# A change to a kernel

A Trainium2 kernel in raw Bass. Each change is traced through the code before it is run; then its result is given, and at the end why.

## The inputs

From the reference program:

~~~python
D_MODEL = 2048
BATCH = 1
SEQ = 256
DEPTH = 2
PLE_DIM = 256
EPS = 1e-6
RW_HEAD_DIM = 64
RW_WIDTH = D_MODEL // 4
RW_HEADS = RW_WIDTH // RW_HEAD_DIM
RW_DECAY_RANK = 32
RW_AAA_RANK = 32
RW_GATE_RANK = 96
RW_LN_EPS = 64e-5
RW_COLS = 3 * RW_WIDTH + RW_DECAY_RANK + RW_AAA_RANK + RW_GATE_RANK
GD_HEAD_DIM = 128
GD_WIDTH = 3 * D_MODEL // 8
GD_HEADS = GD_WIDTH // GD_HEAD_DIM
GD_CONV = 5
GD_CHUNK = 64
GD_COLS = 4 * GD_WIDTH + 4 * GD_HEADS
ML_V_DIM = 128
ML_QK_DIM = 64
ML_WIDTH = D_MODEL - RW_WIDTH - GD_WIDTH
ML_HEADS = ML_WIDTH // ML_V_DIM
ML_CHUNK = 64
ML_GATE_CAP = 15.0
ML_COLS = 2 * ML_HEADS * ML_QK_DIM + 2 * ML_WIDTH + 4 * ML_HEADS
N_IN = RW_COLS + GD_COLS + ML_COLS
D_FF = 11 * D_MODEL // 4
FFN_CONV = 3
kernel_name = "hybrid_rwkv7_gdn_mlstm_encoder"
~~~

The reference program's inputs, by name, type and shape:

~~~text
x: float32 [1, 256, 2048]
p: float32 [2, 1, 256, 256]
norm_mix: float32 [2, 2048]
w_in: float32 [2, 2048, 7120]
rw_shift_mu: float32 [2, 2, 1696]
rw_w0: float32 [2, 2, 512]
rw_w2: float32 [2, 2, 32, 512]
rw_a0: float32 [2, 2, 512]
rw_a2: float32 [2, 2, 32, 512]
rw_g2: float32 [2, 96, 512]
rw_k_k: float32 [2, 512]
rw_k_a: float32 [2, 512]
rw_r_k: float32 [2, 8, 64]
rw_ln_g: float32 [2, 512]
rw_ln_b: float32 [2, 512]
gd_conv_w: float32 [2, 5, 2304]
gd_a_log: float32 [2, 2, 6]
gd_dt_bias: float32 [2, 2, 6]
gd_norm_g: float32 [2, 128]
ml_i_bias: float32 [2, 2, 6]
ml_f_bias: float32 [2, 2, 6]
ml_norm_g: float32 [2, 768]
w_out: float32 [2, 2048, 2048]
norm_ffn: float32 [2, 2048]
w_up: float32 [2, 2048, 11264]
ffn_conv_w: float32 [2, 3, 11264]
ffn_conv_b: float32 [2, 11264]
w_down: float32 [2, 5632, 2048]
norm_ple: float32 [2, 2048]
w_ple_gate: float32 [2, 2048, 2048]
w_ple_proj: float32 [2, 256, 2048]
norm_final: float32 [2048]
~~~

## The kernel

This version passes the check below. Parts that the changes do not touch are left out, as marked.

~~~python
from contextlib import ExitStack
import math
import concourse.bass as bass
from concourse import mybir
from concourse.bass import ds
F32 = mybir.dt.float32
F32R = mybir.dt.float32r
BF16 = mybir.dt.bfloat16
I16 = mybir.dt.int16
ALU = mybir.AluOpType
ACT = mybir.ActivationFunctionType
AX_X = mybir.AxisListType.X
# ... lines 13 to 15 left out
ML_GATE_CAP = 15.0
KAPPA = math.exp(-0.5)
def trunk(nc, x, p, norm_mix, w_in, rw_shift_mu, rw_w0, rw_w2, rw_a0, rw_a2, rw_g2, rw_k_k, rw_k_a,
# ... lines 19 to 26 left out
    RC = RW // P
    RD, RG = rw_w2.shape[2], rw_g2.shape[1]
    GH = gd_a_log.shape[2]
    GW = GH * P
    MH = ml_i_bias.shape[2]
    MW = MH * P
    GP, MP = GH // 2, MH // 2
    TAPS, FTAPS = gd_conv_w.shape[1], ffn_conv_w.shape[1]
    FF = w_down.shape[1]
    FT = FF // P
    PLE = p.shape[3]
    assert NT == 2 and GP == MP and rw_a2.shape[2] == RD and 2 * RD <= 64 and GH % 2 == 0 and MH % 2 == 0
# ... lines 39 to 43 left out
    MT_C0 = MQ_C0 + MH * P
    GT_W, MT_W = GW + 4 * GH, 2 * MW + 4 * MH
# ... lines 46 to 50 left out
    blocks += [("mlq", b, MQ_C0 + 3 * P * b, [P] * 3) for b in range(MH // 3)]
# ... lines 52 to 85 left out
    with ExitStack() as ctx:
# ... lines 87 to 124 left out
        epsb = sb("epsb", [P, 4])
# ... lines 126 to 132 left out
        st = sb("st", [P, 4, 4])
# ... lines 134 to 137 left out
        gy = sb("gy", [P, 2, NT, 4 * MH])
        mgates = sb("mgates", [P, 3, NT, 2 * MH])
# ... lines 140 to 145 left out
        zwords = RC * 3 * T + 2 * T + 3 * GH * T + NT * GT_W + MH * T + NT * MT_W
# ... lines 147 to 177 left out
        zmq = zpart(MH * T).rearrange("p (c t) -> p c t", t=T)
# ... lines 179 to 192 left out
        mrow = [cs[d][0:MH, 0:T] for d in range(2)]
# ... lines 194 to 205 left out
        NAMES = """consts masks h_in rows_in mixp_in pin_in proj_in nf_in mixp_free w2_in mln_in
# ... lines 207 to 210 left out
            rw_u rw_uf rw_state rw_s0 rw_pv2 rw_rf2 rw_u2 rw_uf2 rw_y rw_yc rw_var rw_rstd rw_done
# ... lines 212 to 214 left out
            ml_x ml_tanh ml_f ml_ln ml_g ml_rt ml_rows ml_back ml_backc ml_expm ml_sig ml_in ml_sc ml_mb ml_arg ml_d
# ... lines 216 to 218 left out
        S = {n: sem(n) for n in NAMES}
# ... lines 220 to 252 left out
        def row_pieces():
            for name, src, n in ROW_SRC:
                r, done = rows[name], 0
                while done < n:
                    k = min(n - done, P - (r + done) % P)
                    yield done, (r + done) // P, (r + done) % P, k, src
                    done += k
        ROWS_TOTAL = 16 * len(list(row_pieces()))
        def mixer_params(L):
# ... lines 262 to 264 left out
            for i, src in enumerate((gd_dt_bias, gd_a_log, ml_i_bias, ml_f_bias)):
                yield gpar[:, i, :], src[L].rearrange("d h -> (d h)").partition_broadcast(P)
# ... lines 267 to 288 left out
        def _(sp):
            for t in range(NT):
                sp.dma_start(H[:, t, :], x[0, t * P:(t + 1) * P, :]).then_inc(S["h_in"], 16)
            def load(slot, src, w, n, behind=None):
# ... lines 293 to 295 left out
                sp.dma_start(ring[:, slot % RING, :, 0:w], src).then_inc(S[f"landed{slot % RING}"], 16)
            def load_rows(layer, pieces):
                for r, tile, p0, k, src in pieces:
                    a = src(layer)[r:r + k, :]
# ... lines 300 to 307 left out
            with sp.Fori(0, DEPTH) as L:
                base = sp.snap(L * SL)
                gated = sp.snap(L * NU + (NU + 1))
                for i, b in enumerate(blocks):
                    if i == 1:
                        sp.wait_ge(S["mixp_free"], L + 1)
                        for dst, src in mixer_params(L):
                            sp.dma_start(dst, src).then_inc(S["mixp_in"], 16)
# ... lines 316 to 362 left out
        def _(pool):
            def sel(dst, src, op, base, pattern, cm, fill=0.0):
                return pool.affine_select(out=dst, in_=src, compare_op=op, fill=fill, base=base,
                                          pattern=pattern, channel_multiplier=cm)
            for dst, v in ((ones[:], 1.0), (one_h[:], 1.0), (ident[:], 0.0), (headones[:], 0.0), (prow, 0.0),
                           (epsb[:, 0:1], EPS), (epsb[:, 1:2], RW_LN_EPS), (epsb[:, 2:3], 1.0)):
# ... lines 369 to 406 left out
            with pool.Fori(0, DEPTH) as L:
# ... lines 408 to 448 left out
                def rw_out(c, n):
                    cols = slice(c * P, (c + 1) * P)
                    y2 = OL[:, 0:2, :]
                    pool.wait_ge(S["rw_rstd"], n + 1)
                    pool.tensor_tensor(o4, o4, bc(st[:, 2, :], 64), ALU.mult)
# ... lines 454 to 534 left out
        def _(pe):
# ... lines 536 to 670 left out
            for L in range(DEPTH):
# ... lines 672 to 742 left out
                def gate_sums():
                    pe.wait_ge(S["gd_gl"], L + 1)
                    for d in range(2):
                        for t in range(NT):
                            mm(ps[5][:, 2 * GH * t + GH * d:2 * GH * t + GH * d + GH], incl[d][:],
                               gates[:, 0, t, GH * d:GH * d + GH], True, True)
                    for t in range(NT):
                        last = mm(ps[5][:, 64 + 2 * GH * t:64 + 2 * GH * (t + 1)], ones[:], gates[:, 0, t, :], True, True)
                    last.then_inc(S["gd_cum"], 1)
                def rw_pair(c, more):
                    n = pe.snap(L * RC + c)
                    n2 = pe.snap(n * 2)
                    n4 = pe.snap(n * 4)
                    n8 = pe.snap(n * 8)
                    m2 = pe.snap(L * (2 * (RC + GP)) + c * 2)
                    ar, vt = ARC[c % 2], Vm[c % 2]
                    def output_scores():
                        if c:
                            pe.wait_ge(S["rw_yc"], n)
                        for d in range(2):
                            pe.wait_ge(S["rw_scc"], n8 + (d + 3))
                            for h in range(2):
                                for t in range(NT):
                                    hp = slice(64 * h, 64 * h + 64)
                                    last = mm(ps[4 * d + 1 + 2 * h][:, T * (1 - h) + t * P:T * (1 - h) + (t + 1) * P], KB[d][hp, 1, t * P:(t + 1) * P],
                                              ar[d][hp, t, 1, :], True, True)
                            last.then_inc(S["rw_sc"], 1)
                    def keys_turned():
                        for d in range(2):
                            pe.wait_ge(S["rw_scc"], n8 + (d + 5))
                            F = FIRST[d]
                            for j in range(2):
                                last = turn(ps[4 * d + 3][:, T + j * P:T + (j + 1) * P], KB[d][:, j, F * P:(F + 1) * P])
                            last.then_inc(S["rw_sc"], 1)
                        if more:
                            rw_norms(c + 1, n + 1)
                    def second_scores():
                        rw_scores(c, 1)
                        pe.wait_ge(S["rw_scc"], n8 + 1)
                    def early_values():
                        pe.wait_ge(S["rw_scc"], n8 + 8)
                        pe.wait_ge(S["rw_vtc"], n + 1)
                        pe.wait_ge(S["rw_masked"], n4 + 2)
                        if more:
                            pe.wait_ge(S["rw_rn"], n + 2)
                            pe.wait_ge(S["rw_vtc"], n + 2)
                        for d in range(2):
                            F = FIRST[d]
# ... lines 791 to 799 stand in the diff
                    inside = {(lv, phase, 0): keep_quarters_busy for lv in range(2, LEV - 1) for phase in "xt"}
                    inside[2, "x", 0] = busy_beside_keys
                    for phase in "xt":
                        inside[LEV - 1, phase, 0] = lambda: keep_quarters_busy(1)
                    inside[0, "x", 1] = lambda: rw_scores(c, 0)
                    inside[0, "t", 0] = second_scores
                    inside[0, "t", 1] = lambda: pe.wait_ge(S["rw_scc"], n8 + 2)
                    invert(m2, lambda d, j: scores[d][:, 2, j, :], hooks, inside)
                    for d in range(2):
                        F = FIRST[d]
                        inverted(m2, d)
                        pe.wait_ge(S["rw_rf"], n2 + (d + 1))
                        for h in range(2):
                            last = mm(ps[4 * d][:, P * h:P * h + P], TT[d][:, 2 * h + F, :], rf[d][:, 0, :], True, True)
                        last.then_inc(S["rw_u"], 1)
                    keep_busy()
                    keep_busy()
                    if not more:
                        pe.wait_ge(S["gd_cumc"], L + 1)
                    for d in range(2):
                        F = FIRST[d]
                        pe.wait_ge(S["rw_uf"], n2 + (d + 1))
                        mm(ps[4 * d + 1][:, 0:P], KBt[d][:, 0, :], vt[:, F, :], True, False)
                        mm(ps[4 * d + 1][:, 0:P], KBt[d][:, 1, :], uf[d][:, 0, :], False, True).then_inc(S["rw_state"], 1)
                    keep_busy()
                    keep_busy()
                    for d in range(2):
                        B = 1 - FIRST[d]
                        pe.wait_ge(S["rw_s0"], n2 + (d + 1))
                        mm(own(ps[4 * d + 2][:, 0:T]), ar[d][:, B, 0, :], S0[d][:, 0, :], True, False)
                        for h in range(2):
                            last = mm(ps[4 * d + 2][:, P * h:P * h + P], scores[d][:, 0, 2 * h + B, :], vt[:, B, :], False, h == 1)
                        last.then_inc(S["rw_pv2"], 1)
                    keep_busy()
                    keep_busy()
                    for d in range(2):
                        B = 1 - FIRST[d]
                        pe.wait_ge(S["rw_rf2"], n2 + (d + 1))
                        for h in range(2):
                            last = mm(ps[4 * d][:, T + P * h:T + P * h + P], TT[d][:, 2 * h + B, :], rf[d][:, 1, :], True, True)
                        last.then_inc(S["rw_u2"], 1)
                    keep_busy()
                    keep_busy()
                    for d in range(2):
                        pe.wait_ge(S["rw_uf2"], n2 + (d + 1))
                    if more:
# ... lines 846 to 865 left out
                pe.wait_ge(S["ml_g"], L + 1)
                for j in range(2):
                    for d in range(2):
                        for t in range(NT):
                            last = turn(ps[(1, 6)[j]][0:MH, d * T + t * P:d * T + (t + 1) * P],
                                        gy[:, 0, t, 2 * MH * j + MH * d:2 * MH * j + MH * d + MH])
                last.then_inc(S["ml_rt"], 1)
                mh = slice(0, MH)
                def ml_pair(n, n2, stage):
                    if stage == 1:
                        pe.wait_ge(S["ml_in"], n + 1)
                        for d in range(2):
                            for h in range(2):
                                last = mm(ps[4 * d + 3][:, h * T:(h + 1) * T], small[mh, 8 + h:9 + h].to_broadcast([MH, P]),
# ... lines 880 to 903 left out
                def ml_back():
                    pe.wait_ge(S["ml_rows"], L + 1)
                    for j, rowt in enumerate((TN[0], TT[0])):
                        rr = mono(rowt[0:MH, :, :], 4)
                        for d in range(2):
                            for t in range(NT):
                                q = (4 * j + 2 * d + t) * MH
                                last = mm(ps[6][:, q:q + MH], rr[:, d * T + t * P:d * T + (t + 1) * P], ident[0:MH, 0:MH], True, True)
# ... lines 912 to 1113 left out
        def _(act):
            act.wait_ge(S["consts"], 1)
            def a(o_, i_, f, **kw):
                return act.activation(o_, i_, f, **kw)
# ... lines 1118 to 1125 left out
            def rms(q):
# ... lines 1127 to 1130 left out
                return a(small[:, 2:2 + NT], small[:, 0:NT], ACT.Sqrt, scale=1.0 / D, bias=epsb[:, 0:1])\
                    .then_inc(S["rms_ready"], 1)
            def ready_logs():
                act.preload_act_table_set("natural_log")
            def ready_exps():
                act.preload_act_table_set("exp_and_others")
            def rsqrt(o_, i_, scale, bias):
                a(o_, i_, ACT.Ln, scale=scale, bias=bias)
                act.drain()
                return a(o_, o_, ACT.Exp, scale=-0.5)
            def rw_keys(c):
                kc = rows["k_k"] + c
                a(ch[:, 1, :], zrw[:, c + RC, :], ACT.Copy, scale=par[:, kc:kc + 1])
                act.drain()
                a(ch[:, 2, :], ch[:, 1, :], ACT.Square).then_inc(S["rw_sq"], 1)
            def rw_factors(c):
                for d in range(2):
                    last = a(ch[:, 5 - 5 * d, :], swa[c][:, 1, d, :], ACT.Identity,
                      scale=par[:, rows["k_a"] + c:rows["k_a"] + c + 1], bias=k_a1[:, c:c + 1])
                return last
            def rw_norms(c, n, logs, exps, banks=(1, 5)):
                if logs:
                    act.wait_ge(S["rw_ssq"], n + 1)
                    a(ch[:, 3, :], ps[banks[0]][:, 0:T], ACT.Ln, bias=epsb[:, 0:1])
                    if c > 1:
                        act.wait_ge(S["rw_var"], n - 1)
                        a(st[:, 2, :], st[:, 1, :], ACT.Ln, scale=1.0 / 64, bias=epsb[:, 1:2])
                    ready_exps()
                if exps:
                    act.drain()
                    a(ch[:, 3, :], ch[:, 3, :], ACT.Exp, scale=-0.5)
                    if c > 1:
                        a(st[:, 2, :], st[:, 2, :], ACT.Exp, scale=-0.5).then_inc(S["rw_rstd"], 1)
                    rc = rows["r_k"] + c
                    a(ch[:, 2, :], zrw[:, c, :], ACT.Copy, scale=par[:, rc:rc + 1])
# ... lines 1166 to 1170 left out
            def rw_decays(c, n2, d):
                act.wait_ge(S["rw_cs"], n2 + (d + 1))
                for t in range(NT):
                    a(ew[d][:, 1, t * P:(t + 1) * P], up_to[d][:, t, :], ACT.Exp, scale=KAPPA, bias=mid[d][:, 5 + t:6 + t])
                act.drain()
                for t in range(NT):
                    a(sums[d][:, t, :], sums[d][:, t, :], ACT.Exp, scale=-KAPPA, bias=mid[d][:, t:t + 1])
                a(mid[d][:, 3 + c % 2:4 + c % 2], mid[d][:, 2:3], ACT.Exp, scale=-1.0)
                act.drain()
                a(third(ew[d][:, 2, :], 2), ahead_of[d], ACT.Copy, scale=-1.0).then_inc(S["rw_exp"], 1)
# ... lines 1181 to 1212 left out
            def turned_hi(psum_sem, hi_sem, q8, row=None, groups=range(4), first=0):
                for g in groups:
                    for t in range(NT):
# ... lines 1216 to 1219 left out
                        for c in range(4 if row is not None else 0):
                            k = 4 * g + c
                            last = a(uhi[:, k, t * P:(t + 1) * P], bank[:, c, :], ACT.Copy, scale=par[:, row + k:row + k + 1])
# ... lines 1223 to 1230 left out
            for L in range(DEPTH):
                sl = act.snap(L * SL)
                la = act.snap(L * (16 * SL // RING))
                def activated(i):
# ... lines 1235 to 1241 left out
                    if kind == "lora":
                        a(zlora[0:RD, 0, :], zlora[0:RD, 0, :], ACT.Tanh)
# ... lines 1244 to 1253 left out
                def lora(c, banks):
                    act.wait_ge(S["lora_psum"], L * 4 + (c + 1))
                    for j, nm in enumerate(("w0", "a0")):
                        for d in range(2):
                            col = rows[nm] + RC * d + c
                            last = a(swa[c][:, j, d, :], ps[banks[j]][:, d * T:(d + 1) * T], ACT.Sigmoid, bias=par[:, col:col + 1])
# ... lines 1260 to 1279 left out
                    if (i, k) == (NB - 1, 6):
                        lora(3, (2, 3))
                    if (i, k) == (NB - 1, 8):
                        act.wait_ge(S["gate_psum"], L + 1)
                        for t in range(NT):
                            last = a(sgate[:, t, :], ps[6 + t][:, :], ACT.Copy)
                        last.then_inc(S["gate_ready"], 1)
                        activated(NB - 2)
                        activated(NB - 1)
                def centre(i):
                    kind, b, c0, tiles = blocks[i]
                    if kind not in MIXED:
                        return
                    act.wait_ge(S["blk_evac"], L * NB + (i + 1))
                    for c, w in enumerate(tiles):
                        if kind == "rw":
                            sc, dst = mu_mid[:, RC * b + c:RC * b + c + 1], zrw[:, RC * b + c, :]
                        elif kind == "lora":
                            sc, dst = mu_mid[0:w, 3 * RC + c:3 * RC + c + 1], zlora[0:w, c, :]
                        else:
                            col = rows["conv"] + TAPS // 2 * 3 * GH + 3 * b + c
                            sc, dst = par[:, col:col + 1], zgd[:, 3 * b + c, :]
                        last = a(dst, blk_raw[0:w, c, :], ACT.Copy, scale=sc)
                    last.then_inc(S["blk_centre"], 1)
                for i, (kind, b, c0, tiles) in enumerate(blocks):
                    end = SL_IN + KSLOTS * (i + 1)
                    for k in range(1, KSLOTS + 1):
                        split_hi(sl, la, end - KSLOTS + AHEAD + (k - 1), end - KSLOTS + AHEAD + k)
                        if i == 0 and k in (1, 2):
                            turned_hi("ut_psum", "ut_hi", L * 24, rows["norm0"], (1 + k,), first=4)
                        if i == 0 and k == 4:
                            squares(act.snap(L * (3 * NO)), NO - 1, mono(XS[1][:, :, :]))
                            rms(L * 3 + 1)
                        if i == 0 and k == KSLOTS:
                            act.wait_ge(S["rep_psum"], L * 2 + 1)
                            a(rstd_row, ps[3][:, 0:T], ACT.Copy).then_inc(S["rep_ready"], 1)
                        if k == 1 and i:
                            centre(i - 1)
                        if k == 6 and 0 < i < NB - 2:
                            activated(i - 1)
                        beside(i, k)
                    if kind not in BY_CHANNEL:
                        continue
                    act.wait_ge(S["slot_done"], sl + (RING + end))
                    for c, w in enumerate(tiles):
                        dst = zmq[:, 3 * b + c, :] if kind == "mlq" else blk_raw[0:w, c, :]
# ... lines 1326 to 1353 stand in the diff
                    n6 = act.snap(n * 6)
                    m2 = act.snap(L * (2 * (RC + GP)) + c * 2)
                    for h in range(2):
                        for d in range(2):
                            act.wait_ge(S["rw_sc"], n6 + (d + 1))
                            a(scores[d][:, 0:2, 2 * h:2 * h + 2, :],
                              ps[4 * d + 2 - h][:, :].rearrange("p (t k c) -> p k t c", t=2, k=2), ACT.Copy).then_inc(S["rw_scc"], 1)
                    def between_levels(lv):
                        if lv == 0:
                            for d in range(2):
                                act.wait_ge(S["rw_sc"], n6 + (d + 3))
                                for h in range(2):
                                    last = a(scores[d][:, 3, 2 * h:2 * h + 2, :],
                                             third(ps[4 * d + 1 + 2 * h][:, T * (1 - h):T * (2 - h)], 2), ACT.Copy)
                                last.then_inc(S["rw_scc"], 1)
                            if more:
                                rw_keys(c + 1)
                                ready_logs()
                        if lv == 1:
                            for d in range(2):
                                act.wait_ge(S["rw_sc"], n6 + (d + 5))
                                a(mono(KBt[d][:, :, :], 2), ps[4 * d + 3][:, T:2 * T], ACT.Copy).then_inc(S["rw_scc"], 1)
# ... lines 1376 to 1398 stand in the diff
                            act.wait_ge(S["ml_arg"], n2 + (d + 1))
                            a(ml_flat(d), ml_flat(d), ACT.Exp, scale=-1.0).then_inc(S["ml_d"], 1)
                def turned_out(q):
                    for t in range(NT):
                        act.wait_ge(S["yt_psum"], q + (t + 1))
                        a(yhi[:, :, t * P:(t + 1) * P], third(ps[(1, 5)[t]][:, :], 4), ACT.Copy).then_inc(S["yt_hi"], 1)
                def partial_out(ng, sg, i):
                    act.wait_ge(S["wo_added"], ng + (i - 1))
                    act.wait_ge(S["slot_done"], sg + (RING + SL_OUT + 2 * i + 2))
                    for t in range(NT):
                        last = a(partial[i % 2][:, t, :], ps[OUT_BANKS[i][t]][:, :], ACT.Copy)
                    last.then_inc(S["wo_evac"], 1)
                def split_out(sg, lg, slot):
                    split_hi(sg, lg, SL_OUT + slot, SL_OUT + slot + 1)
                def square_logs(n, banks=(1, 5)):
                    act.wait_ge(S["gd_ssq"], n + 1)
                    for j in range(2):
                        a(mono(ewg[j], 2), ps[banks[j]][:, :], ACT.Ln, bias=epsb[:, 0:1])
                def norms():
                    for j in range(2):
                        last = a(ewg[j], ewg[j], ACT.Exp, scale=-0.5)
                    last.then_inc(S["gd_rn"], 1)
                for i in range(GP):
                    n = act.snap(L * GP + i)
                    n2 = act.snap(n * 2)
                    sg = act.snap(sl + i * OUT_SLOTS)
                    lg = act.snap(la + i * (16 * OUT_SLOTS // RING))
                    ng = act.snap(L * (GP * NO) + (i * NO + 2))
                    m2 = act.snap(L * (2 * (RC + GP)) + (i * 2 + 2 * RC))
                    if i == 0:
                        square_logs(n, (7, 5))
                        act.drain()
                        norms()
                        act.wait_ge(S["ml_backc"], L + 1)
                        a(mgates[:, 2, :, :], mgates[:, 1, :, :], ACT.Exp, scale=-1.0).then_inc(S["ml_expm"], 1)
                    n4 = act.snap(n2 * 2)
                    for d in range(2):
                        for j in range(2):
                            act.wait_ge(S["gd_arg"], n4 + (2 * d + j + 1))
                            a(scores[d][:, j, :, :], scores[d][:, j, :, :], ACT.Exp).then_inc(S["gd_d"], 1)
                        if d == 0:
                            turned_out(act.snap(L * 8 + i * 2))
                    act.wait_ge(S["gd_vt"], n + 1)
                    a(mono(Vt, 4), ps[2][:, :], ACT.Copy).then_inc(S["gd_vtc"], 1)
                    act.wait_ge(S["gd_kt"], n + 1)
                    a(mono(OT, 4), ps[3][:, :], ACT.Copy).then_inc(S["gd_ktc"], 1)
# ... lines 1445 to 1457 left out
                    for src, dst, lo, done in (("gd_u", ufg, 0, "gd_uf"), ("gd_us", KBt, T, "gd_usc")):
                        if src == "gd_us":
                            partial_out(ng, sg, 2)
                            ready_logs()
                            act.wait_ge(S["ml_ss"], n + 1)
                            rsqrt(st[:, 2, :], st[:, 1, :], 1.0 / P, epsb[:, 0:1]).then_inc(S["ml_rstd"], 1)
                        for d in range(2):
                            act.wait_ge(S[src], n2 + (d + 1))
                            a(mono(dst[d][:, :, :], 2), ps[4 * d][:, lo:lo + T], ACT.Copy).then_inc(S[done], 1)
                    split_out(sg, lg, 9)
                    ready_logs()
                    if i < GP - 1:
# ... lines 1470 to 1472 left out
                        ready_logs()
                        partial_out(ng, sg, 3)
                    act.wait_ge(S["gd_ss"], n + 1)
                    a(st[:, 2, :], st[:, 1, :], ACT.Ln, scale=1.0 / P, bias=epsb[:, 0:1])
                    act.drain()
                    a(st[:, 2, :], st[:, 2, :], ACT.Exp, scale=-0.5).then_inc(S["gd_rstd"], 1)
# ... lines 1479 to 1492 left out
                def up_centre(i, n, g):
# ... lines 1494 to 1496 left out
                    for c in range(4):
                        tap = rows["fconv"] + FTAPS // 2 * 2 * FT + FT * g + c
                        bias = rows["fbias"] + FT * g + c
                        last = a(up_buf(g)[:, c, :], up_raw(g)[:, c, :], ACT.Identity, scale=par[:, ds(i * 4 + tap, 1)],
                                 bias=par[:, ds(i * 4 + bias, 1)])
# ... lines 1502 to 1544 left out
                for i in range(NO):
# ... lines 1546 to 1562 left out
                    for t in range(NT):
                        last = a(mono(TN[t][:, :, :], 4), ps[4 * (1 - i % 2) + t][:, :], ACT.Sigmoid, scale=small[:, 4 + t:5 + t])
                    last.then_inc(S["ple_sig"], 1)
            a(small[:, 10:11], epsb[:, 0:1], ACT.Sqrt)
# ... lines 1567 to 1569 left out
            for h in range(2):
                cols = slice(h * D // 2, (h + 1) * D // 2)
                a(weighted[:, 1, cols], weighted[:, 1, cols], ACT.Copy, scale=small[:, 5:6]).then_inc(S["fin_out1"], 1)
        @block.vector
        def _(v):
# ... lines 1575 to 1578 left out
            MUL, ADD, SUB, MAX, MIN = ALU.mult, ALU.add, ALU.subtract, ALU.max, ALU.min
# ... lines 1580 to 1587 left out
            def mix_params():
                for dst, m0, m1, k in ((0, rows["mu"], rows["mu"] + 3 * RC, 3 * RC), (3 * RC, rows["mu_wa"], rows["mu_wa"] + 1, 1),
                                       (3 * RC + 1, rows["mu_g"], rows["mu_g"] + 1, 1)):
                    v.tensor_tensor(mu_mid[:, dst:dst + k], par[:, m0:m0 + k], par[:, m1:m1 + k], ADD)
                v.drain()
                v.tensor_scalar(k_a1[:, :], par[:, rows["k_a"]:rows["k_a"] + RC], -1.0, 1.0, MUL, ADD)
                v.tensor_scalar(mu_mid[:, :], mu_mid[:, :], -1.0, 1.0, MUL, ADD)
# ... lines 1595 to 1614 left out
            def add_taps(groups):
                for k in range(len(groups[0][2])):
                    for psum, z, taps in groups:
                        off, w = taps[k]
                        lo, hi = max(0, -off), T - max(0, off)
                        last = v.scalar_tensor_tensor(z[:, lo:hi], psum[:, lo + off:hi + off], w, z[:, lo:hi], MUL, ADD)
# ... lines 1621 to 1623 left out
            def add_residual(i, end, sl):
                v.wait_ge(S["slot_done"], sl + (RING + end))
                for t in range(NT):
                    hh = H[:, t, 512 * i:512 * i + 512]
                    last = v.tensor_tensor(hh, hh, ps[2 * i + t][:, :], ADD)
# ... lines 1629 to 1661 left out
            def head_squares(fam, sq):
# ... lines 1663 to 1665 left out
                v.tensor_reduce(st[:, 1, :], sq, AX_X, ADD).then_inc(S[fam + "_ss"], 1)
            def head_out(i, n, fam, gain, gate, col):
                v.wait_ge(S[fam + "_rstd"], n + 1)
                v.tensor_tensor(OL, OL, bc(st[:, 2, :], P), MUL)
# ... lines 1670 to 1683 left out
            for L in range(DEPTH):
                sl = v.snap(L * SL)
                def rw_scans(c, d):
# ... lines 1687 to 1689 left out
                    for t in range(NT):
# ... lines 1691 to 1693 left out
                        v.tensor_tensor_scan(o_, i_, i_, 0.0, ADD, ALU.bypass)
                def rw_middles():
# ... lines 1696 to 1700 left out
                    for d in range(2):
                        F = FIRST[d]
                        e = LAST_COL[d] + 1 - d
                        v.scalar_tensor_tensor(mid[d][:, 2:3], sums[d][:, F, e:e + 1], KAPPA, mid[d][:, 5 + F:6 + F], MUL, ADD)
                    v.drain()
                    for d in range(2):
                        v.tensor_tensor(mid[d][:, 2:3], mid[d][:, 2:3], mid[d][:, 1 - FIRST[d]:2 - FIRST[d]], ADD)
# ... lines 1708 to 1725 left out
                for i, (kind, b, c0, tiles) in enumerate(blocks):
# ... lines 1727 to 1737 left out
                        if k < rounds:
                            if k == 0:
                                v.wait_ge(S["blk_centre"], L * count_to(NB, MIXED) + count_to(i - 1, MIXED))
                            else:
                                v.drain()
                            last = add_taps([(raw, z, taps[k:k + 1]) for raw, z, taps in groups])
                            if k == rounds - 1:
                                last.then_inc(S["blk_taps"], 1)
                    if i == NB - 2:
                        for d in range(2):
                            rw_scans(0, d)
                        rw_middles()
                        v.tensor_copy(scores[0][:, 2, :, :], bmid(ident[:, :], 4))
                    if kind in BY_CHANNEL:
                        if i == 0:
                            v.wait_ge(S["rep_ready"], L * 2 + 1)
                        v.wait_ge(S["blk_low"], L * count_to(NB, BY_CHANNEL) + count_to(i, BY_CHANNEL))
                        for c, w in enumerate(tiles):
                            dst = zmq[:, 3 * b + c, :] if kind == "mlq" else blk_raw[0:w, c, :]
                            v.tensor_tensor(dst, ps[g + c][0:w, 0:T], dst, ADD)
                        v.drain()
                        if kind == "lora":
                            for c, w in enumerate(tiles):
                                dst = blk_raw[0:w, c, :]
                                last = v.tensor_tensor(dst, dst, rstd_row[0:w, :], MUL)
                        else:
                            dst = zmq[:, 3 * b:3 * b + 3, :] if kind == "mlq" else blk_raw[:, 0:len(tiles), :]
                            last = v.tensor_tensor(dst, dst, bmid(rstd_row, len(tiles)), MUL)
                    else:
                        v.wait_ge(S["slot_done"], sl + (RING + end))
                        zt, w = (zgt, GT_W // 2) if kind == "gdt" else (zmt, MT_W // 4)
                        for t in range(NT):
                            last = v.tensor_scalar(zt[:, t, w * b:w * b + w], ps[g + t][:, 0:w], small[:, 4 + t:5 + t], None, MUL)
                    last.then_inc(S["blk_evac"], 1)
                def rw_coefficients(c, n):
                    v.wait_ge(S["rw_coef"], n + 1)
                    v.tensor_copy(coef[:, c % 2, :, :].rearrange("p t h -> p (t h)"), ps[2][:, 0:2 * NT])
                NG, NM = 2 * GH, 2 * MH
                fy = gy[:, 0, :, NM:2 * NM]
                def gate_logs(lv):
                    if lv == 0:
                        v.tensor_tensor(gx[:, 0, :, 0:NG], zgt[:, :, GW:GW + NG], bmid(gpar[:, 0, :], NT), ADD)
                        v.tensor_scalar(gx[:, 0, :, NG:2 * NG], zgt[:, :, GW + NG:GW + 2 * NG], -1.0, None, MUL)
                        for j in range(2):
                            last = v.tensor_tensor(gy[:, 0, :, NM * j:NM * (j + 1)],
                                                   zmt[:, :, 2 * MW + NM * j:2 * MW + NM * (j + 1)], bmid(gpar[:, 2 + j, :], NT), ADD)
# ... lines 1784 to 1811 stand in the diff
                        v.wait_ge(S["gd_exp"], L + 1)
                        v.wait_ge(S["gd_silu"], L * 2 + 2)
                    q_, k_, v_ = (zgd[:, ds(i * 2 + GH * j, 2), :] for j in range(3))
                    v.tensor_copy(gs[:, :, :], gflat[:, :, ds(i * 2, 2)])
                    v.tensor_copy(chg, v_)
                    v.tensor_tensor(KB[0][:, :, :], q_, q_, MUL)
                    v.tensor_tensor(KB[1][:, :, :], k_, k_, MUL).then_inc(S["gd_sq"], 1)
                o2h = OL[:, 0:2, :].rearrange("p t (h c) -> p t h c", c=64)
                def rw_variance(n):
                    v.wait_ge(S["rw_sqd"], n + 1)
                    v.tensor_reduce(st[:, 1, :], ch[:, 4, :].rearrange("p (g c) -> p g c", c=64), AX_X, ADD).then_inc(S["rw_var"], 1)
                def rw_start(n2):
                    for d in range(2):
                        v.wait_ge(S["rw_nt"], n2 + (d + 1))
                        v.tensor_copy(st[:, 3, d:d + 1], ps[4 * d][:, 0:1])
                        for h in range(2):
                            v.copy_predicated(mono(scores[d][:, 2, 2 * h:2 * h + 2, :]), mono(pred[d][:, :, :]).bitcast(I16),
                                              ps[4 * d + h][:, 0:T])
                        invert_start(d, scores[d][:, 2, :, :])
                def rw_pair(c, more):
                    n = v.snap(L * RC + c)
                    n2 = v.snap(n * 2)
                    m2 = v.snap(L * (2 * (RC + GP)) + c * 2)
                    def between_levels(lv):
                        if c and lv == 0:
                            rw_variance(n - 1)
                        if more and lv in (0, 1):
                            rw_scans(c + 1, lv)
                        if more and lv == 2:
                            rw_middles()
                        if lv == 4:
                            for d in range(2):
                                v.wait_ge(S["rw_pv"], n2 + (d + 1))
                                v.tensor_copy(third(rf[d][:, 0, :], 2), own(ps[4 * d + 3][:, 0:T])).then_inc(S["rw_rf"], 1)
                        if not more:
                            gate_logs(lv)
                    invert(m2, between_levels)
                    for d in range(2):
                        v.wait_ge(S["rw_state"], n2 + (d + 1))
                        v.scalar_tensor_tensor(S0[d][:, 0, :], ps[4 * d + 1][:, 0:P], mid[d][:, 3 + c % 2:4 + c % 2], headones[:, :],
                                               MUL, MUL).then_inc(S["rw_s0"], 1)
                    if more:
                        rw_coefficients(c + 1, n + 1)
                        rw_start(v.snap(n2 + 2))
                    if c:
                        v.wait_ge(S["rw_done"], n)
                    v.wait_ge(S["rw_y"], n2 + 1)
# ... lines 1859 to 1861 left out
                    v.tensor_tensor(o2h, o2h, own2(ps[7][:, :]), ADD).then_inc(S["rw_yc"], 1)
                    if not more:
# ... lines 1864 to 1876 left out
                lf_r, F_r, e_r, M_r, m_r = (mono(b_[0:MH, :, :], 4) for b_ in (XS[0], XS[1], TN[0], TN[1], TT[0]))
                v.tensor_copy(lf_r, ps[6][0:MH, :])
# ... lines 1879 to 1881 left out
                for o_, i_ in zip(halves(F_r), halves(lf_r)):
                    v.tensor_tensor_scan(o_, i_, i_, 0.0, ADD, ALU.bypass)
                v.drain()
                v.tensor_tensor(e_r, ps[1][0:MH, :], F_r, SUB)
                v.drain()
                for o_, i_ in zip(halves(M_r), halves(e_r)):
                    v.tensor_tensor_scan(o_, i_, i_, 0.0, MAX, ALU.bypass)
# ... lines 1889 to 1891 left out
                v.tensor_tensor(m_r, F_r, M_r, ADD).then_inc(S["ml_rows"], 1)
                v.wait_ge(S["ml_back"], L + 1)
                v.tensor_copy(mgates[:, 0:2, :, :].rearrange("p k t g -> p (k t g)"), ps[6][:, 0:8 * MH]).then_inc(S["ml_backc"], 1)
                mflat = mgates[:, :, :, :].rearrange("p k t g -> p (k t g)").rearrange("p (a h) -> p a h", h=MH)
                def ml_pair(i, n, n2, stage):
                    if stage == 0:
# ... lines 1898 to 1903 left out
                        v.tensor_copy(small[0:MH, 8:10], ident[0:MH, ds(i * 2, 2)]).then_inc(S["ml_in"], 1)
                    if stage == 1:
                        for d in range(2):
                            v.wait_ge(S["ml_mb"], n2 + (d + 1))
                            for h in range(2):
                                for j in range(NT):
                                    last = v.tensor_scalar(ml_flat(d)[:, h, j, :], ps[4 * d + 3][:, h * T:(h + 1) * T],
                                                           mgs[:, 2 * d + j, h:h + 1], 0.0, SUB, MAX)
# ... lines 1912 to 1920 left out
                    if stage in (4, 5):
# ... lines 1922 to 1924 left out
                        for h in range(2):
                            v.tensor_scalar(st[:, 3, 2 * h:2 * h + 2], nd[h][:, :, P], -1.0, None, MUL)
                        v.drain()
                        for h in range(2):
                            v.tensor_tensor(st[:, 0, 2 * h:2 * h + 2], nd[h][:, :, P], st[:, 3, 2 * h:2 * h + 2], MAX)
                        v.drain()
                        for h in range(2):
                            v.tensor_tensor(st[:, 0, 2 * h:2 * h + 2], st[:, 0, 2 * h:2 * h + 2], mgs[:, 8 + 2 * d:10 + 2 * d, h], MAX)
                        v.drain()
                        v.reciprocal(st[:, 0, :], st[:, 0, :])
                        v.drain()
                        dst = OL if d == 0 else msq
                        for h in range(2):
                            last = v.tensor_tensor(dst[:, 2 * h:2 * h + 2, :], nd[h][:, :, 0:P], bc(st[:, 0, 2 * h:2 * h + 2], P), MUL)
# ... lines 1939 to 1947 left out
                for i in range(GP):
# ... lines 1949 to 1992 left out
                    for d in range(2):
                        masked_scores(d, 0)
                        v.drain()
                        v.tensor_tensor(scores[d][:, 2, :, :], scores[d][:, 2, :, :], bmid(ident[:, :], 4), ADD)
# ... lines 1997 to 2010 left out
                    v.tensor_tensor(OL, OL, msq, ADD)
# ... lines 2012 to 2015 left out
                    for d in range(2):
                        B = 1 - FIRST[d]
                        v.wait_ge(S["gd_ks"], n2 + (d + 1))
                        for h in range(2):
                            v.scalar_tensor_tensor(rf[d][:, h, :], ps[4 * d + 2][:, h * P:(h + 1) * P], gs[:, 4 + 2 * B + d, h:h + 1],
                                                   TN[d][:, 2 * h + B, :], MUL, ADD)
# ... lines 2022 to 2033 left out
                    for d in range(2):
# ... lines 2035 to 2037 left out
                        else:
                            v.tensor_tensor(mono(OL, 4), mono(OL, 4), ps[7][:, :], ADD)
                        v.drain()
                        ob = o4[:, :, 1 - FIRST[d], :]
                        v.tensor_tensor(ob, ob, XS[d][:, 2:4, :], ADD)
# ... lines 2043 to 2063 left out
                def up_sum(n, g):
                    v.wait_ge(S["up_vlow" if g else "up_glow"], n + 1)
                    for c in range(4):
                        v.tensor_tensor(up_raw(g)[:, c, :], up_raw(g)[:, c, :], ps[4 * g + c][:, 0:T], ADD)
# ... lines 2068 to 2116 left out
                for i in range(NO):
# ... lines 2118 to 2137 left out
                    for t in range(NT):
                        hh = H[:, t, 512 * i:512 * i + 512]
                        last = v.tensor_tensor(hh, hh, mono(TN[t][:, :, :], 4), ADD)
# ... lines 2141 to 2172 left out
~~~

## The check

Each version is built for the chip and then run in the instruction-level simulator with its race detector on. The run must end, and the outputs must be finite and agree with the reference within bounds. A version can fail by a data race, a semaphore race, a deadlock, NaN or inf, wrong values, a read of memory that it has not written, or a refusal by the build. The simulator fills memory that was never written with NaN and refuses most reads of bytes that still belong to an earlier tile.

## Change 1, to the kernel above

~~~diff
--- before.py
+++ after.py
@@ -791,9 +791,11 @@
                             for h in range(2):
                                 last = mm(ps[4 * d + 3][:, P * h:P * h + P], scores[d][:, 0, 2 * h + F, :], vt[:, F, :], True, True)
                             last.then_inc(S["rw_pv"], 1)
-                    hooks = {0: output_scores, 1: keys_turned, 4: early_values}
-                    if not more:
-                        hooks[3] = gate_sums
+                    def values_and_sums():
+                        early_values()
+                        if not more:
+                            gate_sums()
+                    hooks = {0: output_scores, 1: keys_turned, 4: values_and_sums}
                     def busy_beside_keys():
                         pe.wait_ge(S["rw_scc"], n8 + 7)
                         keep_quarters_busy()
@@ -1326,28 +1328,30 @@
                         last = a(dst, ps[4 * (1 - i % 2) + c][0:w, T:2 * T], ACT.Copy)
                     last.then_inc(S["blk_low"], 1)
                 def gate_factors(lv):
-                    if lv == 1:
+                    fg = gy[:, 1, :, 2 * MH:4 * MH]
+                    if lv == 0:
+                        act.wait_ge(S["ml_x"], L + 1)
+                        a(gy[:, 1, :, :], gy[:, 0, :, :], ACT.Tanh, scale=1.0 / ML_GATE_CAP).then_inc(S["ml_tanh"], 1)
                         act.wait_ge(S["gd_sp"], L + 1)
                         a(gpar[:, 1, :], gpar[:, 1, :], ACT.Exp)
                         a(gx[:, 1, :, :], gx[:, 1, :, :], ACT.Exp, scale=-1.0)
+                    if lv == 2:
+                        act.wait_ge(S["ml_f"], L + 1)
+                        a(fg, fg, ACT.Exp, scale=-1.0)
+                        ready_logs()
                         act.drain()
                         a(gx[:, 1, :, :], gx[:, 1, :, :], ACT.Ln, bias=epsb[:, 2:3]).then_inc(S["gd_ln"], 1)
-                        act.wait_ge(S["ml_x"], L + 1)
-                        a(gy[:, 1, :, :], gy[:, 0, :, :], ACT.Tanh, scale=1.0 / ML_GATE_CAP).then_inc(S["ml_tanh"], 1)
-                    if lv == 3:
-                        act.wait_ge(S["ml_f"], L + 1)
-                        fg = gy[:, 1, :, 2 * MH:4 * MH]
-                        a(fg, fg, ACT.Exp, scale=-1.0)
-                        act.drain()
                         a(fg, fg, ACT.Ln, bias=epsb[:, 2:3]).then_inc(S["ml_ln"], 1)
-                    if lv == 5:
+                    if lv == 6:
                         act.wait_ge(S["gd_cumc"], L + 1)
                         a(gates[:, 3, :, :], gates[:, 2, :, :], ACT.Exp)
                         a(gates[:, 4, :, :], gates[:, 4, :, :], ACT.Exp)
                         a(gates[:, 5, :, :], gates[:, 1, :, :], ACT.Exp).then_inc(S["gd_exp"], 1)
-                def rw_rstd(n):
+                def rw_rstd_log(n):
                     act.wait_ge(S["rw_var"], n + 1)
-                    rsqrt(st[:, 2, :], st[:, 1, :], 1.0 / 64, epsb[:, 1:2]).then_inc(S["rw_rstd"], 1)
+                    a(st[:, 2, :], st[:, 1, :], ACT.Ln, scale=1.0 / 64, bias=epsb[:, 1:2])
+                def rw_rstd_exp():
+                    return a(st[:, 2, :], st[:, 2, :], ACT.Exp, scale=-0.5).then_inc(S["rw_rstd"], 1)
                 def rw_pair(c, more):
                     n = act.snap(L * RC + c)
                     n2 = act.snap(n * 2)
@@ -1376,23 +1380,31 @@
                             if more:
                                 rw_factors(c + 1)
                                 rw_norms(c + 1, n + 1, True, False)
-                            else:
-                                rw_rstd(n - 1)
                         if more and lv == 2:
                             rw_norms(c + 1, n + 1, False, True)
                         if more and lv in (3, 4):
                             rw_decays(c + 1, n2 + 2, lv - 3)
                         if not more:
                             gate_factors(lv)
+                            if lv == 2:
+                                rw_rstd_log(n - 1)
+                                ready_exps()
+                            if lv == 3:
+                                rw_rstd_exp()
                     t1(m2, between_levels)
                     for src, dst, k, done in (("rw_u", uf, 0, "rw_uf"), ("rw_pv2", rf, 1, "rw_rf2"), ("rw_u2", uf, 1, "rw_uf2")):
                         for d in range(2):
                             bank = {"rw_u": ps[4 * d][:, 0:T], "rw_pv2": ps[4 * d + 2][:, 0:T], "rw_u2": ps[4 * d][:, T:2 * T]}[src]
                             act.wait_ge(S[src], n2 + (d + 1))
                             a(third(dst[d][:, k, :], 2), own(bank), ACT.Copy).then_inc(S[done], 1)
+                        if src == "rw_u" and not more:
+                            gate_factors(6)
                 for c in range(RC):
                     rw_pair(c, c < RC - 1)
-                rw_rstd(act.snap(L * RC + (RC - 1)))
+                ready_logs()
+                rw_rstd_log(act.snap(L * RC + (RC - 1)))
+                act.drain()
+                rw_rstd_exp()
                 def ml_pair(n2, lv):
                     if lv == 2:
                         for d in range(2):
@@ -1784,28 +1796,29 @@
                         last.then_inc(S["ml_x"], 1)
                         v.drain()
                         v.scalar_tensor_tensor(gx[:, 1, :, :], gx[:, 0, :, :], -1.0, gx[:, 0, :, :], MUL, MAX).then_inc(S["gd_sp"], 1)
-                    if lv == 2:
+                    if lv == 1:
+                        v.wait_ge(S["ml_tanh"], L + 1)
+                        v.tensor_scalar(gy[:, 0, :, 0:NM], gy[:, 1, :, 0:NM], ML_GATE_CAP, None, MUL)
+                        v.tensor_scalar(fy, gy[:, 1, :, NM:2 * NM], -ML_GATE_CAP, None, MUL)
+                        v.drain()
+                        v.scalar_tensor_tensor(gy[:, 1, :, NM:2 * NM], fy, -1.0, fy, MUL, MAX).then_inc(S["ml_f"], 1)
+                    if lv == 3:
                         v.wait_ge(S["gd_ln"], L + 1)
                         v.scalar_tensor_tensor(gx[:, 2, :, :], gx[:, 0, :, :], 0.0, gx[:, 1, :, :], MAX, ADD)
                         v.drain()
                         v.scalar_tensor_tensor(gates[:, 0, :, :], gx[:, 2, :, 0:NG], -1.0, bmid(gpar[:, 1, :], NT), MUL, MUL)
                         v.tensor_scalar(gates[:, 1, :, :], gx[:, 2, :, NG:2 * NG], -1.0, None, MUL).then_inc(S["gd_gl"], 1)
-                        v.wait_ge(S["ml_tanh"], L + 1)
-                        v.tensor_scalar(gy[:, 0, :, 0:NM], gy[:, 1, :, 0:NM], ML_GATE_CAP, None, MUL)
-                        v.tensor_scalar(fy, gy[:, 1, :, NM:2 * NM], -ML_GATE_CAP, None, MUL)
+                        v.wait_ge(S["ml_ln"], L + 1)
+                        v.scalar_tensor_tensor(fy, fy, 0.0, gy[:, 1, :, NM:2 * NM], MAX, ADD)
                         v.drain()
-                        v.scalar_tensor_tensor(gy[:, 1, :, NM:2 * NM], fy, -1.0, fy, MUL, MAX).then_inc(S["ml_f"], 1)
-                    if lv == 4:
+                        v.tensor_scalar(fy, fy, -1.0, None, MUL).then_inc(S["ml_g"], 1)
+                    if lv == 5:
                         v.wait_ge(S["gd_cum"], L + 1)
                         v.tensor_copy(gates[:, 2, :, :].rearrange("p t g -> p (t g)"), ps[5][:, 0:NT * NG])
                         v.drain()
                         v.tensor_tensor(gates[:, 0, :, :], gates[:, 2, :, :], gates[:, 1, :, :], ADD)
                         v.tensor_tensor(gates[:, 4, :, :].rearrange("p t g -> p (t g)"), ps[5][:, 64:64 + NT * NG],
                                         gates[:, 2, :, :].rearrange("p t g -> p (t g)"), SUB).then_inc(S["gd_cumc"], 1)
-                        v.wait_ge(S["ml_ln"], L + 1)
-                        v.scalar_tensor_tensor(fy, fy, 0.0, gy[:, 1, :, NM:2 * NM], MAX, ADD)
-                        v.drain()
-                        v.tensor_scalar(fy, fy, -1.0, None, MUL).then_inc(S["ml_g"], 1)
                 gflat = gates[:, :, :, :].rearrange("p k t g -> p (k t g)").rearrange("p (a h) -> p a h", h=GH)
                 def gd_prepare(i):
                     if i == 0:
~~~

### Trace

1. Hunks in diff order.
 - PE: `gate_sums` moves from hook 3 to hook 4, after `early_values`. It touches ps[5], `gd_gl` and `gd_cum`.
 - ACT `gate_factors`: tanh and the first exponentials run at lv 0. The `fg` exponential and both logs run at lv 2, and the gate exponentials run under the number 6. Buffers are gx, gy, gpar and gates; semaphores are `ml_x`, `gd_sp`, `ml_tanh`, `ml_f`, `gd_ln`, `ml_ln`, `gd_cumc` and `gd_exp`.
 - ACT `rw_rstd` splits into `rw_rstd_log` and `rw_rstd_exp`, on st[:,1], st[:,2], `rw_var` and `rw_rstd`.
 - ACT `rw_pair`: for the last pair the log goes to lv 2 and the exp to lv 3; `gate_factors(6)` follows the `rw_u` copies. The tail after all pairs becomes log, drain, exp.
 - DVE `gate_logs`: the tanh product moves to lv 1, the gate logs and `ml_g` to lv 3, and the cumulative sums to lv 5.

2. Does hook 4 on PE close a cycle? `early_values` increments `rw_pv` before `gate_sums` runs `pe.wait_ge(S["gd_gl"], L + 1)`. DVE increments `gd_gl` at lv 3, before its lv 4 wait on `rw_pv`. DVE lv 5 waits `gd_cum`, given by PE at hook 4. For L = 0 the `gd_gl` and `gd_cum` values are 1, for L = 1 they are 2, with one increment per layer. Every wait points to an earlier level, so no cycle shows here.

3. Is ps[5] free at hook 4? `gate_sums` writes columns 0 to 4*GH - 1 and 64 to 64 + 4*GH - 1. With GH = 6 these are 0:24 and 64:88. `early_values` writes ps[3] and ps[7]. In this pair the score copies from ps[5] are behind: ACT's h = 1, d = 1 copy is the fourth `rw_scc`, and PE has waited `n8 + 8`, which covers the lv 0 and lv 1 copies too. The state matmul to ps[5] comes after `pe.wait_ge(S["gd_cumc"], L + 1)`. The banks used by `invert`, `keep_busy` and `keep_quarters_busy` are in left-out lines, so their part is not decided.

4. The gate chain across ACT and DVE:
 - DVE lv 0 gives `ml_x` and `gd_sp`.
 - ACT lv 0 takes `ml_x`, gives `ml_tanh`, takes `gd_sp`, and exponentiates gpar[:,1] and gx[:,1].
 - DVE lv 1 takes `ml_tanh` and gives `ml_f`.
 - ACT lv 2 takes `ml_f`, gives `gd_ln` and `ml_ln`.
 - DVE lv 3 takes both, and gives `gd_gl` and `ml_g`.
 The new close pairing is ACT lv 0 on DVE lv 0. DVE lv 0 first does `rw_variance(n - 1)`, which waits `rw_sqd`. Whether DVE reaches lv 0 needs ACT's own level copy, and whether that copy precedes the hook inside `t1` is left out. The printed waits show no cycle.

5. Hazards inside those hunks.
 - gx[:,1] is written by Exp at lv 0 and read by Ln at lv 2. `act.drain()` stands between.
 - `fg` is written by Exp and read by Ln at lv 2; the same drain follows the Exp. `ready_logs()` sits between and changes no data.
 - gpar[:,1] is written at lv 0, drained at lv 2, and read by DVE after `gd_ln`.
 - `fy` is written by DVE at lv 1, drained, and read at lv 3. There the add writes it, a drain follows, and the negation increments `ml_g`. ACT's Tanh read of gy[:,0] finished before DVE rewrites it, by `ml_tanh`.
 - The DVE overwrite of gates[:,0] at lv 5 follows `gd_cum`, incremented by the last sum matmul, so PE has read it.

6. Levels 5 and 6. The old ACT branch `if lv == 5` produced `gd_exp`, which DVE awaits, so ACT's levels do reach 5. DVE's new lv 5 needs `invert` to call its hook at 5; `LEV` and that loop are left out. If ACT's hook also reached 6, `gate_factors(6)` would run twice; a 128-wide doubling inversion started from pairs would have six levels, 0 to 5. Neither can be read off, so neither becomes a finding. `gate_factors(6)` waits `gd_cumc` after both `rw_uf` increments, so PE is not held by ACT there, and DVE's lv 5 does not need `gd_exp`.

7. The moved normaliser. For the last pair c = RC - 1 = 3, at L = 0 n = 3. `rw_rstd_log(2)` waits `rw_var` for 3, the increment of `rw_variance(2)` at DVE lv 0. Then:
 `a(st[:, 2, :], st[:, 1, :], ACT.Ln, scale=1.0 / 64, bias=epsb[:, 1:2])`
 with no increment, then `ready_exps()`. At lv 3:
 `return a(st[:, 2, :], st[:, 2, :], ACT.Exp, scale=-0.5).then_inc(S["rw_rstd"], 1)`.
 Does anything order this read after the write of st[:,2]?

8. The lines between the two. The only drain at lv 2 is in `gate_factors(2)`, ahead of the log. At lv 3 `gate_factors(3)` matches no branch and emits nothing. The log raises no semaphore, so a wait in `t1` could cover it only through a later ACT increment that ACT then awaits, directly or through other engines. The level 3 operands depend on the inverse after level 2, whose ACT copies belong to level 2. Whether a level 3 copy is itself answered before the lv 3 hook, or `t1` drains, is left out.

9. Could order on the ACT queue be enough? The Trainium skill's page on the Vector engine reports a missing semaphore leaving a following dependent operand stale, and names the same for a ScalarE accumulator output read as the next `scale`. It says one intervening DVE op removed it in the DVE measurement; it does not extend that to a race detector or to ACT. FIFO issue is therefore no ordering claim. ACT pipeline overlap between successive ACTIVATEs (about 93 ns) is stated by the ScalarE page.

10. Does the table load serve? The skill measures a drain beside `ACT_TABLE_LOAD` on silicon, but does not say that `preload_act_table_set` publishes completion to the simulator's detector. The sibling code has exactly this shape: `rw_norms` ends its log half at lv 1 with `ready_exps()`, `t1` work follows, and the exp half at lv 2 opens with `act.drain()` before `ACT.Exp` on st[:,2]. The former `rw_rstd` went through `rsqrt`, with its drain between Ln and Exp. The new tail also has `act.drain()` between the halves. Only the lv 2 to lv 3 pair has lost it. On the printed lines this read after write is unordered.

11. The other side of st[:,2]. Pool waits `rw_rstd` n + 1 before its multiply. The count stays one per pair: pairs 0 and 1 come from `rw_norms` with arguments 2 and 3, pair 2 from lv 3, and pair 3 from the tail. Counts match 4 per layer. The later `rw_rstd` could hold Pool longer, but PE first needs `rw_masked` at hook 4, and ACT's lv 3 depends on no hook 4 result. No printed deadlock follows.

12. Weighing. The gate chain, the counts and the ps[5] accesses close where printed, apart from unseen level counts and filler banks. The one open hazard is ACT's Ln write of st[:,2] at lv 2 against its Exp read and rewrite at lv 3 in the last pair, with no drain or semaphore on the printed path. It would be met first in layer 0, as a data race. The forecast would turn to a pass only if unseen lines of `t1` order the two.

Verdict before the run: it fails with a data race (chance of passing: 35 in 100).

### Result

The version failed with a data race.

~~~text
RaceCondition: Single-core race (core 0)
READ(st_78) without proper synchronization with prior op WRITE(st_78) which is Activation instruction #490, but this READ is only synchronized with Activation instructions through #487.
Prior Instruction I-18700 : ACT Activation wait:S[rw_var]>=3 out=[dt.float32@st_78_set+8:[[16, 128], [1, 4]]] in=[dt.float32@st_78_set+4:[[16, 128], [1, 4]], dt.float32@epsb_73_set+1:[[4, 128], [1, 1]], 0.015625, 0] func=ActivationFunctionType.Ln 
Current Instruction I-18706 : ACT Activation out=[dt.float32@st_78_set+8:[[16, 128], [1, 4]]] in=[dt.float32@st_78_set+8:[[16, 128], [1, 4]], 0, -0.5, 0] func=ActivationFunctionType.Exp  update:S[rw_rstd]++1
~~~

## Trying a fix

Steps 8, 10 and 12 found this fault. Write #490 is the Ln of `rw_rstd_log(n - 1)`, started by `rw_var` 3; the read is the Exp of `rw_rstd_exp()`, which increments `rw_rstd` but is ordered only through #487. A drain before that Exp supplies the order; the tail has one.

~~~diff
--- before.py
+++ after.py
@@ -1391,4 +1391,5 @@
                                 ready_exps()
                             if lv == 3:
+                                act.drain()
                                 rw_rstd_exp()
                     t1(m2, between_levels)
~~~

The drain stands between the Ln write and the Exp read of st[:,2], as in `rw_norms` and the new tail. It raises no semaphore and waits only for earlier ACT work, so no count changes and no cycle is added. The risk is a second fault behind the first: the level numbers 5 and 6, or the filler matmuls beside `gate_sums` in ps[5], rest on left-out lines. Chance of passing: 77 in 100.

The patched version passed the check.

The run confirms that a drain before `rw_rstd_exp()` orders the two activations for the checker, and the check found no second fault behind the race; the patched version was not run on a chip. The patch cures the fault and keeps the whole change. The drain could also stand at lv 2, after the Ln.

## Why change 1 failed

The rule is that, off TensorE, order on one engine's queue is not completion: a dependent read needs a drain or an awaited semaphore. It comes from the message and the Trainium skill's PSUM page, by which a drain waits until the engine is idle. Before the change, the drain in `rsqrt` stood between Ln and Exp. A table preload and likely copies of `t1` lie between, so harm on a chip is unclear.

The trace in hindsight. The forecast was right. Steps 7, 8 and 10 decided it and hold: the Ln has no increment, and a drain stands in `rsqrt`, in `rw_norms` and in the tail but is missing between lv 2 and lv 3.

Step 8 left open whether `t1` orders the two, and step 10 whether the preload does; the message settles both in the negative for the checker. Steps 2, 3, 4 and 6 rested partly on left-out lines (filler banks, hook order, level counts). The patched version keeps those accesses and waits and passes, which closes them for the simulator. Step 2 goes too far in one sentence: not every wait points to an earlier level, since DVE's lv 4 wait on `rw_pv` is answered by PE's hook 4. It makes no cycle, because `early_values` increments `rw_pv` before `gate_sums` waits.

To carry over. When a helper with a drain between two dependent instructions of one engine is split, as the Ln-drain-Exp helper was here, check that a drain or an awaited semaphore still stands between the write and the dependent read; a table preload did not count for this checker.
